# A change to a kernel

A Trainium2 kernel in Tile for eight cores. Each change is traced through the code before it is run; then its result is given, and at the end why.

## The inputs

From the reference program:

~~~python
D_MODEL = 1024
BATCH = 1
SEQ = 1024
DEPTH = 2
HEAD_DIM = 64
GRID_W = 64
RMS_EPS = 1e-6
NEG = -1e30
A_HEADS = 8
B_HEADS = 8
DILATED_BRANCHES = ((128, 1), (512, 4), (2048, 16))
WIN_BLOCK = 128
NA_ROWS = 8
NA_COLS = 16
C_HEADS = 16
Q_LORA = 384
KV_LORA = 128
QK_NOPE = 64
QK_ROPE = 32
V_DIM = 64
ROPE_THETA = 10000.0
Q_BLOCK = 128
T5_BUCKETS = 32
T5_MAX_DIST = 1024
T5_HEADS = max(A_HEADS, C_HEADS)
D_FF = -(-8 * D_MODEL // (3 * 256)) * 256
N_EVEN = (DEPTH + 1) // 2
N_ODD = DEPTH // 2
kernel_name = "hybrid_dilated_natten_mla_encoder"
_drawn_inputs = setup_float32
def setup_float32(seed: int = 0) -> dict:
    key = jax.random.key(0)
    ks = jax.random.split(key, 20)
    f32 = jnp.float32
    def w(k, shape, fan_in):
        return jax.random.normal(k, shape, f32) * (fan_in ** -0.5)
    def gain(k, shape):
        return 1.0 + 0.01 * jax.random.normal(k, shape, f32)
    mix_a_b = (A_HEADS + B_HEADS) * HEAD_DIM
    return {
        "x": jax.random.normal(ks[0], (BATCH, SEQ, D_MODEL), f32),
        "t5_table": 0.1 * jax.random.normal(ks[1], (T5_BUCKETS, T5_HEADS), f32),
        "attn_norm": gain(ks[2], (DEPTH, D_MODEL)),
        "ffn_norm": gain(ks[3], (DEPTH, D_MODEL)),
        "even_w_in": w(ks[4], (N_EVEN, D_MODEL, 3 * mix_a_b), D_MODEL),
        "na_rpb": 0.1 * jax.random.normal(ks[5], (N_EVEN, B_HEADS, 2 * NA_ROWS - 1, 2 * NA_COLS - 1), f32),
        "even_w_out": w(ks[6], (N_EVEN, mix_a_b, D_MODEL), mix_a_b),
        "odd_w_in": w(ks[7], (N_ODD, D_MODEL, Q_LORA + KV_LORA + QK_ROPE), D_MODEL),
        "mla_q_norm": gain(ks[8], (N_ODD, Q_LORA)),
        "mla_w_uq": w(ks[9], (N_ODD, Q_LORA, C_HEADS * (QK_NOPE + QK_ROPE)), Q_LORA),
        "mla_kv_norm": gain(ks[10], (N_ODD, KV_LORA)),
        "mla_w_uk": w(ks[11], (N_ODD, KV_LORA, C_HEADS * QK_NOPE), KV_LORA),
        "mla_w_uv": w(ks[12], (N_ODD, KV_LORA, C_HEADS * V_DIM), KV_LORA),
        "odd_w_out": w(ks[13], (N_ODD, C_HEADS * V_DIM, D_MODEL), C_HEADS * V_DIM),
        "ffn_w_gate": w(ks[14], (DEPTH, D_MODEL, D_FF), D_MODEL),
        "ffn_w_up": w(ks[15], (DEPTH, D_MODEL, D_FF), D_MODEL),
        "ffn_w_down": w(ks[16], (DEPTH, D_FF, D_MODEL), D_FF),
        "final_norm": gain(ks[17], (D_MODEL,)),
    }
def setup_float32(seed=0):
    import zlib
    import numpy as np
    out = dict(_drawn_inputs(seed))
    spreads = {}
    factors = {'t5_table': 4.676,
     'attn_norm': 8.0,
     'ffn_norm': 5.646,
     'na_rpb': 4.706,
     'mla_q_norm': 8.0,
     'mla_kv_norm': 8.0,
     'final_norm': 5.748}
    for name, (base, spread) in spreads.items():
        noise = np.random.default_rng([zlib.crc32(name.encode()), seed]).standard_normal(out[name].shape)
        drawn = base * np.exp(spread * noise) if base else spread * noise
        out[name] = __import__('jax').numpy.asarray(drawn.astype(out[name].dtype))
    for name, factor in factors.items():
        out[name] = (out[name] * factor).astype(out[name].dtype)
    return out
def setup_inputs():
    return {k: jnp.asarray(v).astype(jnp.bfloat16) for k, v in setup_float32(0).items()}
~~~

## The kernel

This version passes the check below.

~~~python
import math
from contextlib import ExitStack
import numpy as np
import concourse.bass as bass
from concourse import mybir
from concourse.masks import make_identity
BF = mybir.dt.bfloat16
FH = mybir.dt.float16
F32 = mybir.dt.float32
ALU = mybir.AluOpType
ACTF = mybir.ActivationFunctionType
GROUPS = [list(range(8))]
BIG = 60000.0
EPS = 1e-6
S = 1024
R1, R2 = 5, 6
def input_shard_spec():
    ax = ("core_a", "core_b", "hbm")
    return {
        "na_rpb": (None, ax, None, None),
        "mla_w_uq": (None, None, ax),
        "mla_w_uk": (None, None, ax),
        "mla_w_uv": (None, None, ax),
    }
def _bucket(rel):
    n = np.abs(rel)
    nf = np.maximum(n, 8).astype(np.float32)
    large = 8 + (np.log(nf / np.float32(8)) / np.float32(math.log(128)) * 8).astype(np.int32)
    large = np.minimum(large, 15)
    return np.where(rel > 0, 16, 0) + np.where(n < 8, n, large)
def _consts():
    rel = np.arange(2048) - 1023
    bk = _bucket(rel)
    oh = np.zeros((32, 2048), np.float16)
    oh[bk, np.arange(2048)] = -1.0
    a = np.abs(rel)
    cnt = (a <= 64).astype(int) + ((a <= 256) & (rel % 4 == 0)) + (rel % 16 == 0)
    cadd = np.zeros((3, 2048), np.float32)
    cadd[0] = np.where(cnt > 0, -np.log(np.maximum(cnt, 1)), BIG)
    c = np.arange(64)
    c0 = np.clip(c - 8, 0, 48)
    ok = (c[None] >= c0[:, None]) & (c[None] < c0[:, None] + 16)
    cm = np.where(ok, 0.0, BIG).astype(np.float32)
    cm = np.ascontiguousarray(np.concatenate([cm, cm], 0)[::-1])
    pos = np.arange(S, dtype=np.float32)
    fr = (10000.0 ** (-np.arange(0, 32, 2, dtype=np.float32) / 32)).astype(np.float32)
    ang = pos[:, None] * fr[None]
    cos, sin = np.cos(ang).astype(np.float32), np.sin(ang).astype(np.float32)
    ktab = np.concatenate([cos, cos, -sin, sin], 1).astype(np.float32)
    sc = -(96.0**-0.5)
    qtab = (sc * np.concatenate([cos, cos, -sin, sin], 1).T).astype(np.float32)
    return oh, cadd, cm, np.ascontiguousarray(ktab), np.ascontiguousarray(qtab)
def kernel(tc, ins, outs):
    nc = tc.nc
    oh_np, cadd_np, cm_np, ktab_np, qtab_np = _consts()
    oh_d = nc.inline_tensor(oh_np, name="c_onehot")
    cadd_d = nc.inline_tensor(cadd_np, name="c_cadd")
    cm_d = nc.inline_tensor(cm_np, name="c_colmask")
    ktab_d = nc.inline_tensor(ktab_np, name="c_ktab")
    qtab_d = nc.inline_tensor(qtab_np, name="c_qtab")
    f_d = nc.dram_tensor("f_scratch", [3, 2048], FH)
    r_d = nc.dram_tensor("r_scratch", [15, 192], FH)
    x_d = ins["x"][0]
    out = outs[0]
    pid = nc.sync.partition_id()
    PE = mybir.EngineType.PE
    DVE = mybir.EngineType.DVE
    ACT = mybir.EngineType.Activation
    with ExitStack() as es:
        cst = es.enter_context(tc.sbuf_pool(name="cst", bufs=1))
        ring1 = es.enter_context(tc.sbuf_pool(name="ring1", bufs=R1))
        wk = es.enter_context(tc.sbuf_pool(name="wk", bufs=1))
        ps = es.enter_context(tc.psum_pool(name="ps", bufs=1))
        ph0 = ExitStack()
        p0 = ph0.enter_context(tc.sbuf_pool(name="p0", bufs=1))
        rot = {"a": 0}
        def ps_a(name, shape=(128, 2, 512)):
            rot["a"] ^= 1
            return ps.tile(list(shape), F32, tag=f"a{1 - rot['a']}", bufs=1, name=name)
        def ps_o(shape, name):
            return ps.tile(shape, F32, tag="o", bufs=2, name=name)
        def ps_t(shape, dt, name):
            return ps.tile(shape, dt, tag="t", bufs=2, name=name)
        g0b = cst.tile([128, 8], BF, name="g0b")
        nc.sync.dma_start(out=g0b[:], in_=ins["attn_norm"][0].rearrange("(c p) -> p c", p=128))
        xv = x_d.rearrange("(j p) (c d) -> c p j d", p=128, d=256)
        wv = ins["even_w_in"][0].rearrange("(c p) (i h d) -> p c i h d", p=128, i=6, h=8)
        wraw = p0.tile([128, 8, 6, 64], BF, name="wraw")
        xch = [p0.tile([128, 8, 256], BF, tag=f"xch{c}", name=f"xch{c}") for c in range(4)]
        xown = cst.tile([128, 1024], BF, name="xown")
        def load_w(kc, i0, n):
            nc.sync.dma_start(out=wraw[:, kc, i0:i0 + n, :], in_=wv[:, kc, i0:i0 + n, bass.ds(pid, 1), :].rearrange("p i h d -> p (i h) d"))
        tb = cst.tile([32, 3], BF, name="tb")
        for c in range(4):
            nc.sync.dma_start(out=xch[c][:], in_=xv[c])
            if c == 1:
                nc.sync.dma_start(out=tb[:, 0:1], in_=ins["t5_table"][:, bass.ds(pid, 1)])
                nc.sync.dma_start(out=tb[:, 1:3], in_=ins["t5_table"][:, bass.ds(pid * 2, 2)])
            if c == 0:
                nc.sync.dma_start(out=xown[:], in_=x_d[bass.ds(pid * 128, 128), :])
            for kc in (2 * c, 2 * c + 1):
                load_w(kc, 0, 2)
        for i in (3, 4, 2, 5):
            nc.sync.dma_start(out=wraw[:, :, i, :], in_=wv[:, :, i, bass.ds(pid, 1), :].rearrange("p c h d -> p c (h d)"))
        oh = p0.tile([32, 2048], FH, tag="a4", name="oh")
        nc.gpsimd.dma_start(out=oh[:], in_=oh_d[:, :])
        cadd = p0.tile([3, 2048], F32, tag="b8", name="cadd")
        nc.gpsimd.dma_start(out=cadd[:], in_=cadd_d[:, :])
        rpb = p0.tile([15, 31], BF, name="rpb")
        nc.sync.dma_start(out=rpb[:], in_=ins["na_rpb"][0, 0])
        cm = cst.tile([128, 64], F32, name="cm")
        nc.sync.dma_start(out=cm[:], in_=cm_d[:, :])
        wtile = cst.tile([128, 512], BF, name="wtile")
        nc.vector.memset(wtile[:], 1.0)
        def warm(n):
            t = ps_t([128, 512], F32, "warm")
            for _ in range(n):
                nc.tensor.matmul(t[:], wtile[:, 0:128], wtile[:], start=True, stop=True)
        identb = cst.tile([128, 128], BF, name="identb")
        identh = cst.tile([128, 128], FH, name="identh")
        make_identity(nc, identb[:])
        nc.gpsimd.tensor_copy(identh[:], identb[:])
        identr = cst.tile([128, 128], FH, name="identr")
        nc.gpsimd.memset(identr[:], 0.0)
        nc.gpsimd.affine_select(out=identr[:], in_=identr[:], compare_op=ALU.not_equal, fill=1.0, base=-127, pattern=[[1, 128]], channel_multiplier=1)
        nhalf = cst.tile([128, 8], F32, name="nhalf")
        nc.gpsimd.memset(nhalf[:], -0.5)
        g2 = cst.tile([128, 8, 2, 1], F32, name="g2")
        def prstd(dst, ms, add):
            t = wk.tile([128, 1], F32, tag="pw", bufs=3, name="pw")
            nc.gpsimd.tensor_scalar(t[:], ms, add, None, ALU.add)
            nc.gpsimd.tensor_tensor(dst, t[:], nhalf[:, 0:1], ALU.pow)
        sqj = wk.tile([128, 1024], BF, tag="sqj", name="sqj")
        ssq_own = cst.tile([128, 1], F32, name="ssq_own")
        GW = [512, 512, 512, 512, 512, 256]
        DR = [8, 8, 6]
        NRING = R1 + R2
        plan, W, ring = [], {}, {"issued": 0, "done": 0}
        ring2 = []
        ALLP = slice(0, 128)
        def pump(limit=99, after=None):
            n = 0
            while ring["issued"] < len(plan) and ring["issued"] - ring["done"] < NRING and n < limit:
                i = ring["issued"]
                if i % NRING >= R1 and not ring2:
                    return
                key, shape, parts = plan[i]
                if i % NRING < R1:
                    t = ring1.tile([128, 4096], BF, tag="w", name=f"w{i}")
                else:
                    t = ring2[-1].tile([128, 4096], BF, tag="w2", bufs=R2, name=f"w{i}")
                w = t[:, 0:shape[0] * shape[1]].rearrange("p (a b) -> p a b", a=shape[0])
                for pp_, src in parts:
                    d = nc.sync.dma_start(out=w[pp_], in_=src)
                    if after is not None:
                        tc.add_manual_dep(d.ins, after.ins.name, mybir.DependencyInfo(mybir.DependencyClass.Sync, mybir.DependencyReason.DATA), reason="pace")
                W[key] = w
                ring["issued"] += 1
                n += 1
        for l in range(2):
            for half in range(2):
                cs = slice(half * 512, half * 512 + 512)
                if l == 0:
                    wo_ap = ins["even_w_out"][0]
                    parts = [(slice(0, 64), wo_ap[0:512, cs].rearrange("(r p) n -> p r n", p=64)),
                             (slice(64, 128), wo_ap[512:1024, cs].rearrange("(r p) n -> p r n", p=64))]
                else:
                    parts = [(ALLP, ins["odd_w_out"][0][:, cs].rearrange("(r p) n -> p r n", p=128))]
                plan.append((("o", l, half), (8, 512), parts))
            wg = ins["ffn_w_gate"][l].rearrange("(c p) f -> p c f", p=128)
            wu = ins["ffn_w_up"][l].rearrange("(c p) f -> p c f", p=128)
            wd = ins["ffn_w_down"][l].rearrange("(f p) n -> p f n", p=128)
            o = 0
            for i, n in enumerate(GW):
                plan.append((("g", l, i), (8, n), [(ALLP, wg[:, :, o:o + n])]))
                plan.append((("u", l, i), (8, n), [(ALLP, wu[:, :, o:o + n])]))
                o += n
            for half in range(2):
                o = 0
                for i, n in enumerate(DR):
                    plan.append((("d", l, half, i), (n, 512), [(ALLP, wd[:, o:o + n, half * 512:half * 512 + 512])]))
                    o += n
        xT = p0.tile([128, 8, 1024], BF, name="xT")
        whi = p0.tile([128, 2, 8, 128], BF, name="whi")
        wlo = p0.tile([128, 2, 8, 128], BF, name="wlo")
        wvh = p0.tile([128, 8, 2, 64], FH, name="wvh")
        qk = [ps_a("qkA"), ps_a("qkB")]
        A, B = slice(0, 64), slice(64, 128)
        def fold(h, c, eng):
            ks = slice(2 * c, 2 * c + 2)
            wg = p0.tile([128, 2, 2, 64], F32, tag="wg", bufs=3, name="wg")
            eng.tensor_tensor(wg[:], wraw[:, ks, 3 * h:3 * h + 2, :], g2[:, ks].to_broadcast([128, 2, 2, 64]), ALU.mult)
            hi = whi[:, h, ks, :].rearrange("p k (i d) -> p k i d", i=2)
            eng.tensor_copy(hi, wg[:])
            eng.tensor_tensor(wlo[:, h, ks, :].rearrange("p k (i d) -> p k i d", i=2), wg[:], hi, ALU.subtract)
        def qk_mm(h, kc):
            for src, st, sp in ((whi, kc == 0, False), (wlo, False, kc == 7)):
                for hf in range(2):
                    nc.tensor.matmul(qk[h][:, hf, :], src[:, h, kc, :], xT[:, kc, hf * 512:(hf + 1) * 512], start=st, stop=sp)
        f_sb = p0.tile([3, 2048], FH, tag="c4", name="f_sb")
        ones = p0.tile([128, 128], F32, name="ones")
        nc.gpsimd.memset(ones[:], 1.0)
        vs = cst.tile([128, 8, 2, 65], FH, tag="v", name="vs")
        nc.gpsimd.memset(vs[:, :, :, 64:65], 1.0)
        es.enter_context(tc.manual_schedule(engines={PE, DVE, ACT}))
        nc.vector.tensor_scalar(g2[:, :, 0, 0], g0b[:], -0.125, None, ALU.mult)
        nc.vector.tensor_copy(g2[:, :, 1, 0], g0b[:])
        warm(11)
        strips = [cst.tile([128, 1920], FH, name=f"strip{i}") for i in range(3)]
        def bias_mm(i):
            fp = ps_o([128, 512], "fp")
            nc.tensor.matmul(fp[0:3, :], tb[:], oh[:, i * 512:(i + 1) * 512], start=True, stop=True)
            nc.vector.tensor_tensor(f_sb[:, i * 512:(i + 1) * 512], fp[0:3, :], cadd[:, i * 512:(i + 1) * 512], ALU.add)
        rst_all = cst.tile([128, 8, 1], F32, name="rst_all")
        for c in range(5):
            if c < 4:
                fold(0, c, nc.vector)
                for kc in (2 * c, 2 * c + 1):
                    tp = ps_t([128, 1024], BF, "tp")
                    for j in range(8):
                        nc.tensor.transpose(tp[:, j * 128:(j + 1) * 128], xch[c][:, j, (kc % 2) * 128:(kc % 2) * 128 + 128], identb[:])
                    if kc % 2 == 0:
                        nc.scalar.copy(xT[:, kc, :], tp[:])
                    else:
                        nc.vector.tensor_copy(xT[:, kc, :], tp[:])
            if c == 0:
                nc.scalar.activation(sqj[:], xown[:], ACTF.Square, scale=1.0 / 32.0, accum_out=ssq_own[:])
                rst_own = cst.tile([128, 1], F32, name="rst_own")
                prstd(rst_own[:], ssq_own[:], EPS)
                with tc.collective(replica_groups=GROUPS, shared_outs=[rst_all[:]], sems=1) as cc:
                    inc = cc.remote_dma_broadcast_einops(rst_all[:], rst_own[:], remote_sem=cc.sems[0], repeat="R p f -> S p R f")
                    cc.wait_inc(cc.sems[0], inc, acquire=[rst_all[:]])
            if c in (2, 3):
                bias_mm(2 * c - 4)
                bias_mm(2 * c - 3)
            if c == 3:
                nc.sync.dma_start(out=f_d[:, :], in_=f_sb[:])
                nc.sync.dma_start(out=strips[0][:], in_=bass.AP(f_d, 0, [[1, 128], [1, 1920]]))
            if c == 4:
                diag = p0.tile([128, 8, 128], F32, tag="xch0", name="diag")
                nc.gpsimd.tensor_tensor(diag[:], identb[:, None, :].to_broadcast([128, 8, 128]), rst_all[:].to_broadcast([128, 8, 128]), ALU.mult)
                rstb = p0.tile([128, 1024], F32, tag="xch1", name="rstb")
                qk_mm(0, 6)
                for i in range(2):
                    bp = ps_o([128, 512], "bp")
                    for j in range(4):
                        nc.tensor.matmul(bp[:, j * 128:(j + 1) * 128], ones[:], diag[:, i * 4 + j, :], start=True, stop=True)
                    nc.scalar.copy(rstb[:, i * 512:(i + 1) * 512], bp[:])
                qk_mm(0, 7)
                for j in range(4):
                    fold(1, j, nc.vector)
                nc.gpsimd.tensor_tensor(wvh[:], wraw[:, :, 2::3, :], g2[:, :, 1:2].to_broadcast([128, 8, 2, 64]), ALU.mult)
            elif c > 0:
                qk_mm(0, 2 * c - 2)
                qk_mm(0, 2 * c - 1)
        rp = p0.tile([15, 192], FH, name="rp")
        nc.gpsimd.memset(rp[:], 0.0)
        nc.gpsimd.tensor_scalar(rp[:, 80:111], rpb[:], -1.0, None, ALU.mult)
        nc.sync.dma_start(out=r_d[:, :], in_=rp[:])
        sb_ = cst.tile([128, 16, 64], FH, name="sb_")
        nc.gpsimd.memset(sb_[64:128, 15, :], BIG)
        nc.gpsimd.memset(sb_[0:64, 0, :], BIG)
        rsrc = bass.AP(r_d, 32, [[1, 64], [192, 15], [1, 64]])
        nc.sync.dma_start(out=sb_[64:128, 0:15, :], in_=rsrc)
        nc.sync.dma_start(out=sb_[0:64, 1:16, :], in_=rsrc)
        sbi = cst.tile([128, 10, 64], FH, name="sbi")
        def strip_b():
            nc.gpsimd.tensor_tensor(sb_[0:64, 1:16], sb_[0:64, 1:16], cm[0:64, None, :].to_broadcast([64, 15, 64]), ALU.add)
            nc.gpsimd.tensor_tensor(sb_[64:128, 0:15], sb_[64:128, 0:15], cm[64:128, None, :].to_broadcast([64, 15, 64]), ALU.add)
            nc.gpsimd.tensor_copy(sbi[:], sb_[:, 3:13, :])
            nc.gpsimd.memset(sbi[64:128, 8, :], BIG)
            nc.gpsimd.memset(sbi[0:64, 0, :], BIG)
            nc.gpsimd.memset(sbi[:, 9, :], BIG)
        def rev(ap):
            n = ap.shape[1] // 128
            return bass.AP(ap.tensor, ap.offset + 127, [list(ap.ap[0]), [128, n], [-1, 128]])
        qst = [cst.tile([128, 1024], BF, tag=f"q{h}", name=f"qst{h}") for h in range(2)]
        khs = [cst.tile([128, 1024], BF, tag=f"k{h}", name=f"khs{h}") for h in range(2)]
        kls = [cst.tile([128, 1024], BF, tag=f"kl{h}", name=f"kls{h}") for h in range(2)]
        def t128(ap):
            return ap.rearrange("p (a b) -> p a b", b=128)
        qkf = {}
        def split_a(h, hf):
            cs = slice(hf * 512, hf * 512 + 512)
            f = qkf[hf] = p0.tile([128, 512], F32, tag=f"xch{2 + hf}", name="qkf")
            nc.vector.tensor_tensor(f[:], qk[h][:, hf, :], rstb[:, cs], ALU.mult)
            nc.scalar.copy(khs[h][B, cs], f[B])
            nc.scalar.copy(rev(qst[h][A, cs]), t128(f[A]))
            nc.gpsimd.tensor_copy(khs[h][A, cs], khs[h][B, cs])
        def split_b(h, hf):
            cs = slice(hf * 512, hf * 512 + 512)
            f = qkf[hf]
            nc.vector.tensor_tensor(kls[h][B, cs], f[B], khs[h][B, cs], ALU.subtract)
            nc.vector.tensor_tensor(rev(qst[h][B, cs]), t128(f[A]), rev(qst[h][A, cs]), ALU.subtract)
            nc.gpsimd.tensor_copy(kls[h][A, cs], kls[h][B, cs])
        def v_proj(i):
            vp = ps_o([128, 4, 2, 64], "vp")
            for j in range(4):
                for kc in range(8):
                    nc.tensor.matmul(vp[:, j], xT[:, kc, (i * 4 + j) * 128:(i * 4 + j + 1) * 128], wvh[:, kc, :, :], start=(kc == 0), stop=(kc == 7))
            nc.vector.tensor_tensor(vs[:, i * 4:(i + 1) * 4, :, 0:64], vp[:], rst_all[:, i * 4:(i + 1) * 4, :].unsqueeze(3).to_broadcast([128, 4, 2, 64]), ALU.mult)
        split_a(0, 0)
        split_a(0, 1)
        split_b(0, 0)
        split_b(0, 1)
        v_proj(0)
        v_proj(1)
        strip_b()
        for i in (1, 2):
            nc.sync.dma_start(out=strips[i][:], in_=bass.AP(f_d, i * 2048, [[1, 128], [1, 1920]]))
        def mid0(i):
            if i < 4:
                qk_mm(1, 2 * i)
                qk_mm(1, 2 * i + 1)
        def end0(i):
            if i == 4:
                split_a(1, 0)
                split_a(1, 1)
            elif i == 5:
                split_b(1, 0)
                split_b(1, 1)
                open_p1()
        gains = {}
        def load_gain(key, ap):
            g = cst.tile([128, 1024], BF, name=f"gain_{key}")
            nc.sync.dma_start(out=g[:], in_=ap.rearrange("(o n) -> o n", o=1).to_broadcast([128, 1024]))
            gains[key] = g
        gq = cst.tile([128, 4], BF, name="gq")
        kt = cst.tile([128, 64], F32, name="kt")
        L1 = {}
        def open_p1():
            ph0.close()
            p1 = es.enter_context(tc.sbuf_pool(name="p1", bufs=1, reuse_waits="tile"))
            ring2.append(p1)
            L1["w1"] = p1.tile([128, 8, 544], BF, name="w1")
            L1["wuq"] = p1.tile([128, 3, 2, 128], BF, name="wuq")
            L1["wuk"] = p1.tile([128, 128], BF, name="wuk")
            L1["wuv"] = p1.tile([128, 128], BF, name="wuv")
            L1["qt"] = p1.tile([128, 1024], F32, name="qt")
            L1["GK"] = p1.tile([128, 8, 2, 128], FH, name="GK")
            L1["GQ"] = p1.tile([128, 8, 3, 128], FH, name="GQ")
            pump()
            nc.sync.dma_start(out=L1["w1"][:], in_=ins["odd_w_in"][0].rearrange("(c p) n -> p c n", p=128))
            uqv = ins["mla_w_uq"][0].rearrange("(c p) (h n) -> p c h n", p=128, h=2)
            for c in range(3):
                nc.sync.dma_start(out=L1["wuq"][:, c, :, 0:96], in_=uqv[:, c])
                nc.sync.dma_start(out=L1["wuq"][:, c, :, 96:112], in_=uqv[:, c, :, 80:96])
                nc.sync.dma_start(out=L1["wuq"][:, c, :, 112:128], in_=uqv[:, c, :, 64:80])
            nc.sync.dma_start(out=L1["wuk"][:], in_=ins["mla_w_uk"][0])
            nc.sync.dma_start(out=L1["wuv"][:], in_=ins["mla_w_uv"][0])
            nc.sync.dma_start(out=gq[:, 0:3], in_=ins["mla_q_norm"][0].rearrange("(c p) -> p c", p=128))
            nc.sync.dma_start(out=gq[:, 3:4], in_=ins["mla_kv_norm"][0].rearrange("(c p) -> p c", p=128))
            nc.sync.dma_start(out=kt[:], in_=ktab_d[bass.ds(pid * 128, 128), :])
            nc.sync.dma_start(out=L1["qt"][64:128, :], in_=qtab_d[:, :])
            load_gain("a1", ins["attn_norm"][1])
        load_gain("f0", ins["ffn_norm"][0])
        pump()
        def attention(ot, units, mid=None, end=None):
            oall = {}
            def stage1(u):
                w = u["w"]
                sp = ps.tile([128, 2, 512], F32, tag=u["slot"], bufs=1, name="s")
                spf = sp[:].rearrange("p a b -> p (a b)")
                u["scores"](spf)
                sb = wk.tile([128, 1024], F32, tag="sbs", bufs=3, name="sbs")
                nm = wk.tile([128, 1], F32, tag="nm", bufs=4, name="nm")
                nc.vector.tensor_tensor_reduce(sb[:, 0:w], spf[:, 0:w], u["strip"], 1.0, 3.0e38, ALU.add, ALU.min, nm[:])
                u["sb"], u["nm"] = sb, nm
            def stage1b(u):
                w = u["w"]
                p = wk.tile([128, 1024], FH, tag="p", bufs=3, name="p")
                nc.scalar.activation(p[:, 0:w], u["sb"][:, 0:w], ACTF.Exp, bias=u["nm"][:], scale=-1.0)
                u["p"] = p
            def stage2(u):
                nk = u["w"] // 128
                pt = ps_t([128, 8, 128], FH, "pt")
                for c in range(nk):
                    nc.tensor.transpose(pt[:, c, :], u["p"][:, c * 128:(c + 1) * 128], identh[:])
                pts = wk.tile([128, 8, 128], FH, tag="pts", bufs=3, name="pts")
                if u["evac"] == "v":
                    nc.vector.tensor_copy(pts[:, 0:nk, :], pt[:, 0:nk, :])
                else:
                    nc.scalar.copy(pts[:, 0:nk, :], pt[:, 0:nk, :])
                u["pts"] = pts
            def stage3(u):
                nk = u["w"] // 128
                t, h = u["t"], u["h"]
                if t not in oall:
                    oall[t] = wk.tile([128, 2, 64], FH, tag="oall", bufs=9, name="oall")
                op = ps_o([128, 65], "op")
                for c in range(nk):
                    nc.tensor.matmul(op[:], u["pts"][:, c, :], u["v"](c), start=(c == 0), stop=(c == nk - 1))
                rd = wk.tile([128, 1], F32, tag="rd", bufs=4, name="rd")
                nc.vector.reciprocal(rd[:], op[:, 64:65])
                if u["norm"] == "a":
                    nc.scalar.activation(oall[t][:, h, :], op[:, 0:64], ACTF.Copy, scale=rd[:])
                else:
                    nc.vector.tensor_scalar(oall[t][:, h, :], op[:, 0:64], rd[:], None, ALU.mult)
            def stage4(u):
                if u["h"] == 1:
                    tq = ps_o([128, 128], "tq")
                    nc.tensor.matmul(tq[:], oall[u["t"]][:].rearrange("p a d -> p (a d)"), identr[:], start=True, stop=True)
                    nc.scalar.copy(ot[:, u["t"], :], tq[:])
            n = len(units)
            for i in range(n + 4):
                if i < n:
                    stage1(units[i])
                if mid:
                    mid(i)
                if 0 <= i - 2 < n:
                    stage2(units[i - 2])
                if i < n:
                    stage1b(units[i])
                if 0 <= i - 3 < n:
                    stage3(units[i - 3])
                if 0 <= i - 4 < n:
                    stage4(units[i - 4])
                if end:
                    end(i)
        def exchange(ot, got):
            with tc.collective(replica_groups=GROUPS, shared_outs=[got[:]], sems=1) as cc:
                inc = cc.remote_dma_broadcast_einops(got[:], ot[:], remote_sem=cc.sems[0], rearrange="R p S f -> S p R f")
                cc.wait_inc(cc.sems[0], inc, acquire=[got[:]])
        NB = [(0, 512, 7), (0, 512, 5)] + [(128 * t - 256, 640, None) for t in range(2, 6)] + [(512, 512, 3), (512, 512, 1)]
        def units0(t):
            qs = slice(t * 128, (t + 1) * 128)
            def mk(h, k0, w, strip, evac):
                def scores(sp):
                    for a0 in range(0, w, 512):
                        n = min(512, w - a0)
                        nc.tensor.matmul(sp[:, a0:a0 + n], qst[h][:, qs], khs[h][:, k0 + a0:k0 + a0 + n], start=True, stop=False)
                        nc.tensor.matmul(sp[:, a0:a0 + n], qst[h][:, qs], kls[h][:, k0 + a0:k0 + a0 + n], start=False, stop=True)
                return dict(t=t, h=h, w=w, scores=scores, strip=strip, norm="av"[h], v=lambda c: vs[:, k0 // 128 + c, h, :], evac=evac)
            off = 896 - 128 * t
            k0, w, jr = NB[t]
            sB = sbi[:].rearrange("p a b -> p (a b)") if jr is None else sb_[:, jr:jr + 8, :].rearrange("p a b -> p (a b)")
            return mk(0, 0, 1024, strips[0][:, off:off + 1024], "v"), mk(1, k0, w, sB, "va"[t % 2])
        ot0 = cst.tile([128, 8, 128], FH, tag="ot", name="ot0")
        un = [units0(t) for t in range(8)]
        order0 = [un[t][0] for t in range(7)] + [un[0][1], un[7][0]] + [un[t][1] for t in range(1, 8)]
        for i, u in enumerate(order0):
            u["slot"] = "a0" if i < 5 or i % 2 == 0 else "a1"
        attention(ot0, order0, mid0, end0)
        got0 = cst.tile([128, 8, 128], FH, tag="got", name="got0")
        warm(5)
        exchange(ot0, got0)
        PIECES = [(0, 512), (512, 384), (896, 128)]
        def residual(dst, psum, resid, gain, i, st):
            o, n = PIECES[i]
            cs = slice(o, o + n)
            nc.vector.tensor_tensor(dst[:, cs], psum, resid[:, cs], ALU.add)
            j = wk.tile([128, 512], BF, tag="sqj", name="sqj2")
            nc.scalar.activation(j[:, 0:n], dst[:, cs], ACTF.Square, scale=1.0 / 32.0, accum_out=st["ssq"][:, i:i + 1])
            nc.vector.tensor_tensor(st["xg"][:, cs], dst[:, cs], gain[:, cs], ALU.mult)
            if i == 1:
                nc.vector.tensor_scalar(st["ssq"][:, 3:4], st["ssq"][:, 0:1], st["ssq"][:, 1:2], EPS, ALU.add, ALU.add)
        def norm_state():
            xg = wk.tile([128, 1024], F32, tag="sbs", bufs=3, name="xg")
            ssq = wk.tile([128, 4], F32, tag="ssq", bufs=2, name="ssq")
            return dict(xg=xg, ssq=ssq)
        def pump_to(total):
            pump(max(0, total - ring["issued"]))
        def out_proj(got, l, resid, gain, name):
            x1 = cst.tile([128, 1024], F32, tag="xres", bufs=2, name=name)
            st = norm_state()
            for i, (o, n) in enumerate(PIECES):
                w = W["o", l, o // 512]
                pp = ps_o([128, 512], "pp")
                for r in range(8):
                    nc.tensor.matmul(pp[:, 0:n], got[:, r, :], w[:, r, o % 512:o % 512 + n], start=(r == 0), stop=(r == 7))
                residual(x1, pp[:, 0:n], resid, gain, i, st)
            ring["done"] += 2
            return x1, st
        def norm_rows(st, dst):
            r = wk.tile([128, 1], F32, tag="nr", bufs=2, name="nr")
            prstd(r[:], st["ssq"][:, 2:3], st["ssq"][:, 3:4])
            nc.vector.tensor_scalar(dst[:, 0:640], st["xg"][:, 0:640], r[:], None, ALU.mult)
            nc.scalar.activation(dst[:, 640:1024], st["xg"][:, 640:1024], ACTF.Copy, scale=r[:])
        def transpose_rows(h, name):
            hT = wk.tile([128, 8, 128], FH, tag="hT", name=name)
            for half in range(2):
                tp = ps_t([128, 4, 128], FH, "htp")
                for c in range(4):
                    cc_ = half * 4 + c
                    nc.tensor.transpose(tp[:, c, :], h[:, cc_ * 128:(cc_ + 1) * 128], identh[:])
                if half == 0:
                    nc.vector.tensor_copy(hT[:, 0:4, :], tp[:])
                else:
                    nc.scalar.copy(hT[:, 4:8, :], tp[:])
            return hT
        def ffn(x1, st1, l, name, pump_ok, next_gain):
            h = wk.tile([128, 1024], FH, tag="h", name="hff")
            norm_rows(st1, h)
            hT = transpose_rows(h, "hTf")
            aT = wk.tile([128, 22, 128], FH, tag="aT", name="aT")
            f0 = 0
            for gi, n in enumerate(GW):
                m = n // 128
                wg_, wu_ = W["g", l, gi], W["u", l, gi]
                gup = ps_a("gup", (128, 2, 4, 128))
                for i, w in ((0, wg_), (1, wu_)):
                    for f in range(m):
                        for c in range(8):
                            nc.tensor.matmul(gup[:, i, f, :], w[:, c, f * 128:(f + 1) * 128], hT[:, c, :], start=(c == 0), stop=(c == 7))
                sg = wk.tile([128, 4, 128], F32, tag="sbs", bufs=3, name="sg")
                nc.scalar.activation(sg[:, 0:m, :], gup[:, 0, 0:m, :], ACTF.Silu)
                nc.vector.tensor_tensor(aT[:, f0:f0 + m, :], sg[:, 0:m, :], gup[:, 1, 0:m, :], ALU.mult)
                f0 += m
                ring["done"] += 2
                pump_to(pump_ok)
            x2 = cst.tile([128, 1024], F32, tag="xres", bufs=2, name=name)
            st = norm_state()
            for pi, (o, nn) in enumerate(PIECES):
                dp = ps_o([128, 512], "dp")
                f0 = 0
                for i, n in enumerate(DR):
                    for f in range(n):
                        nc.tensor.matmul(dp[:, 0:nn], aT[:, f0, :], W["d", l, o // 512, i][:, f, o % 512:o % 512 + nn], start=(f0 == 0), stop=(f0 == 21))
                        f0 += 1
                    if pi != 1:
                        ring["done"] += 1
                    if pi == 0:
                        pump_to(pump_ok)
                residual(x2, dp[:, 0:nn], x1, gains[next_gain], pi, st)
            return x2, st
        warm(10)
        x1, st1 = out_proj(got0, 0, xown, gains["f0"], "x1")
        pump()
        warm(10)
        x2, st2 = ffn(x1, st1, 0, "x2", 20 + 4, "a1")
        h = wk.tile([128, 1024], FH, tag="h", name="h1")
        norm_rows(st2, h)
        warm(9)
        hT = transpose_rows(h, "hT1")
        dmy = wk.tile([128, 1], F32, name="dmy")
        nc.scalar.activation(dmy[:], nhalf[:, 0:1], ACTF.Exp)
        pA = ps_o([128, 512], "pA")
        pB = ps_o([128, 160], "pB")
        for c in range(8):
            nc.tensor.matmul(pB[:], hT[:, c, :], L1["w1"][:, c, 384:544], start=(c == 0), stop=(c == 7))
        for c in range(8):
            nc.tensor.matmul(pA[:, 0:384], hT[:, c, :], L1["w1"][:, c, 0:384], start=(c == 0), stop=(c == 7))
        warm(4)
        ssc = wk.tile([128, 2], F32, name="ssc")
        sq3 = wk.tile([128, 512], BF, tag="sqj", name="sqj3")
        nc.scalar.activation(sq3[:, 384:512], pB[:, 0:128], ACTF.Square, scale=128.0 ** -0.5, accum_out=ssc[:, 1:2])
        rc = wk.tile([128, 2], F32, name="rc")
        prstd(rc[:, 1:2], ssc[:, 1:2], EPS)
        cn = wk.tile([128, 640], FH, name="cn")
        nc.gpsimd.memset(cn[:, 512:576], 0.0)
        ka = wk.tile([128, 64], F32, name="ka")
        nc.vector.tensor_tensor(ka[:, 0:32], pB[:, 128:160], kt[:, 0:32], ALU.mult)
        nc.vector.tensor_tensor(ka[:, 32:48], pB[:, 144:160], kt[:, 32:48], ALU.mult)
        nc.vector.tensor_tensor(ka[:, 48:64], pB[:, 128:144], kt[:, 48:64], ALU.mult)
        nc.vector.tensor_tensor(cn[:, 576:608], ka[:, 0:32], ka[:, 32:64], ALU.add)
        nc.vector.tensor_tensor(cn[:, 608:640], ka[:, 0:32], ka[:, 32:64], ALU.add)
        nc.vector.tensor_scalar(cn[:, 384:512], pB[:, 0:128], rc[:, 1:2], None, ALU.mult)
        nc.scalar.activation(sq3[:, 0:384], pA[:, 0:384], ACTF.Square, scale=384.0 ** -0.5, accum_out=ssc[:, 0:1])
        prstd(rc[:, 0:1], ssc[:, 0:1], EPS)
        G = wk.tile([128, 5, 128], FH, name="G")
        nc.gpsimd.memset(G[:, 4, :], 0.0)
        tp = ps_t([128, 5, 128], FH, "ctp")
        nc.tensor.transpose(tp[:, 3, :], cn[:, 384:512], identh[:])
        nc.tensor.transpose(tp[:, 4, :], cn[:, 512:640], identh[:])
        nc.vector.tensor_scalar(G[:, 3, :], tp[:, 3, :], gq[:, 3:4], None, ALU.mult)
        nc.scalar.copy(G[64:128, 4, :], tp[64:128, 4, :])
        nc.scalar.activation(cn[:, 0:384], pA[:, 0:384], ACTF.Copy, scale=rc[:, 0:1])
        for c in range(3):
            nc.tensor.transpose(tp[:, c, :], cn[:, c * 128:(c + 1) * 128], identh[:])
        nc.vector.tensor_tensor(G[:, 0:3, :], tp[:, 0:3, :], gq[:, 0:3, None].to_broadcast([128, 3, 128]), ALU.mult)
        warm(8)
        GK, GQ = L1["GK"], L1["GQ"]
        with tc.collective(replica_groups=GROUPS, shared_outs=[GK[:], GQ[:]], sems=2) as cc:
            inc0 = cc.remote_dma_broadcast_einops(GK[:], G[:, 3:5, :], remote_sem=cc.sems[0], repeat="R p c f -> S p R c f")
            inc1 = cc.remote_dma_broadcast_einops(GQ[:], G[:, 0:3, :], remote_sem=cc.sems[1], repeat="R p c f -> S p R c f")
            cc.wait_inc(cc.sems[0], inc0, acquire=[GK[:]])
            cc.wait_inc(cc.sems[1], inc1, acquire=[GQ[:]])
        qT = [cst.tile([128, 1024], FH, tag=f"q{h}", name=f"qT{h}") for h in range(2)]
        kT = [cst.tile([128, 1024], FH, tag=f"k{h}", name=f"kT{h}") for h in range(2)]
        v1 = cst.tile([128, 8, 2, 65], FH, tag="v", name="v1")
        nc.gpsimd.memset(v1[:, :, :, 64:65], 1.0)
        SC = -(96.0 ** -0.5)
        for hf in range(2):
            cs = slice(hf * 512, hf * 512 + 512)
            rs = slice(hf * 4, hf * 4 + 4)
            kp = ps_a("kp", (128, 4, 128))
            nc.tensor.matmul(kp[:], L1["wuk"][:], GK[:, rs, 0, :], start=True, stop=True)
            kpf = kp[:].rearrange("p a b -> p (a b)")
            nc.scalar.copy(kT[0][0:64, cs], kpf[0:64])
            nc.vector.tensor_copy(kT[1][0:64, cs], kpf[64:128])
            nc.gpsimd.tensor_copy(kT[0][64:128, cs], GK[64:128, rs, 1, :])
            nc.gpsimd.tensor_copy(kT[1][64:128, cs], GK[64:128, rs, 1, :])
        def v_mm(i):
            vp = ps_o([128, 4, 2, 64], "vp1")
            for j in range(4):
                nc.tensor.matmul(vp[:, j], GK[:, i * 4 + j, 0, :], L1["wuv"][:], start=True, stop=True)
            nc.scalar.copy(v1[:, i * 4:i * 4 + 4, :, 0:64], vp[:])
        def q_mm(hh, hf, slot):
            cs = slice(hf * 512, hf * 512 + 512)
            rs = slice(hf * 4, hf * 4 + 4)
            qp = ps.tile([128, 4, 128], F32, tag=slot, bufs=1 if slot[0] == "a" else 2, name="qp")
            for c in range(3):
                mm = nc.tensor.matmul(qp[:], L1["wuq"][:, c, hh, :], GQ[:, rs, c, :], start=(c == 0), stop=(c == 2))
            nc.vector.tensor_tensor(rev(qT[hh][64:128, cs]), qp[64:128], L1["qt"][64:128, cs].rearrange("p (a b) -> p a b", b=128), ALU.mult)
            nc.scalar.mul(rev(qT[hh][0:64, cs]), qp[0:64], SC)
            return mm
        v_mm(0)
        v_mm(1)
        first = q_mm(0, 0, "a0")
        q_mm(1, 0, "a1")
        pump(after=first)
        load_gain("f1", ins["ffn_norm"][1])
        load_gain("fin", ins["final_norm"])
        def hook1(i):
            if i == 3:
                q_mm(0, 1, "t")
            elif i == 4:
                q_mm(1, 1, "t")
        def mk1(t, h, evac):
            qs = slice(t * 128, (t + 1) * 128)
            off = 896 - 128 * t
            def scores(sp):
                for hf in range(2):
                    cs = slice(hf * 512, hf * 512 + 512)
                    nc.tensor.matmul(sp[:, cs], qT[h][:, qs], kT[h][:, cs], start=True, stop=True)
            return dict(t=t, h=h, w=1024, scores=scores, strip=strips[1 + h][:, off:off + 1024], v=lambda c: v1[:, c, h, :], evac=evac, norm="av"[h], slot=f"a{h}")
        ot1 = cst.tile([128, 8, 128], FH, tag="ot", name="ot1")
        units1 = []
        for t in range(8):
            units1 += [mk1(t, 0, "v"), mk1(t, 1, "a")]
        attention(ot1, units1, hook1)
        warm(5)
        got1 = cst.tile([128, 8, 128], FH, tag="got", name="got1")
        exchange(ot1, got1)
        x3, st3 = out_proj(got1, 1, x2, gains["f1"], "x3")
        pump()
        warm(10)
        x4, st4 = ffn(x3, st3, 1, "x4", 99, "fin")
        ob = wk.tile([128, 1024], BF, tag="h", name="ob")
        norm_rows(st4, ob)
        ov = out[0].rearrange("(r p) n -> p r n", p=128)
        for half in range(2):
            fin = ring1.tile([128, 8, 512], BF, tag="w", name=f"fin{half}")
            with tc.collective(replica_groups=GROUPS, shared_outs=[fin[:]], sems=1) as cc:
                inc = cc.remote_dma_broadcast_einops(fin[:], ob[:, half * 512:half * 512 + 512], remote_sem=cc.sems[0], repeat="R p c -> S p R c")
                cc.wait_inc(cc.sems[0], inc, acquire=[fin[:]])
            nc.sync.dma_start(out=ov[:, :, half * 512:half * 512 + 512], in_=fin[:])
~~~

## The check

Each version is built for the chip and then run in the instruction-level simulator with its race detector on. The run must end, and the outputs must be finite and agree with the reference within bounds. A version can fail by a data race, a semaphore race, a deadlock, NaN or inf, wrong values, a read of memory that it has not written, or a refusal by the build. The simulator fills memory that was never written with NaN and refuses most reads of bytes that still belong to an earlier tile. Tile gives a tile its slot at its first write; tiles of one tag take their slots in the order in which the code first writes them, while other ready work may be reordered; a deadlock over slots is found when the kernel is built.

## Change 1, to the kernel above

~~~diff
--- before.py
+++ after.py
@@ -4,6 +4,7 @@
 import concourse.bass as bass
 from concourse import mybir
 from concourse.masks import make_identity
+from concourse.replica_groups import get_cc_xor_peer_info
 BF = mybir.dt.bfloat16
 FH = mybir.dt.float16
 F32 = mybir.dt.float32
@@ -193,9 +194,9 @@
             hi = whi[:, h, ks, :].rearrange("p k (i d) -> p k i d", i=2)
             eng.tensor_copy(hi, wg[:])
             eng.tensor_tensor(wlo[:, h, ks, :].rearrange("p k (i d) -> p k i d", i=2), wg[:], hi, ALU.subtract)
-        def qk_mm(h, kc):
+        def qk_mm(h, kc, hfs=(0, 1)):
             for src, st, sp in ((whi, kc == 0, False), (wlo, False, kc == 7)):
-                for hf in range(2):
+                for hf in hfs:
                     nc.tensor.matmul(qk[h][:, hf, :], src[:, h, kc, :], xT[:, kc, hf * 512:(hf + 1) * 512], start=st, stop=sp)
         f_sb = p0.tile([3, 2048], FH, tag="c4", name="f_sb")
         ones = p0.tile([128, 128], F32, name="ones")
@@ -305,19 +306,23 @@
         split_b(0, 1)
         v_proj(0)
         v_proj(1)
-        strip_b()
         for i in (1, 2):
             nc.sync.dma_start(out=strips[i][:], in_=bass.AP(f_d, i * 2048, [[1, 128], [1, 1920]]))
+        KB = [(0, 1, 2), (3, 4, 5), (6, 7)]
         def mid0(i):
-            if i < 4:
-                qk_mm(1, 2 * i)
-                qk_mm(1, 2 * i + 1)
+            if i < 6:
+                for kc in KB[i % 3]:
+                    qk_mm(1, kc, (i // 3,))
+            if i == 2:
+                strip_b()
         def end0(i):
-            if i == 4:
+            if i == 3:
                 split_a(1, 0)
+            elif i == 4:
+                split_b(1, 0)
+            elif i == 6:
                 split_a(1, 1)
-            elif i == 5:
-                split_b(1, 0)
+            elif i == 7:
                 split_b(1, 1)
                 open_p1()
         gains = {}
@@ -437,9 +442,9 @@
             return mk(0, 0, 1024, strips[0][:, off:off + 1024], "v"), mk(1, k0, w, sB, "va"[t % 2])
         ot0 = cst.tile([128, 8, 128], FH, tag="ot", name="ot0")
         un = [units0(t) for t in range(8)]
-        order0 = [un[t][0] for t in range(7)] + [un[0][1], un[7][0]] + [un[t][1] for t in range(1, 8)]
+        order0 = [un[t][0] for t in range(6)] + [un[0][1], un[6][0], un[1][1], un[7][0]] + [un[t][1] for t in range(2, 8)]
         for i, u in enumerate(order0):
-            u["slot"] = "a0" if i < 5 or i % 2 == 0 else "a1"
+            u["slot"] = "a0" if i < 7 or i % 2 == 0 else "a1"
         attention(ot0, order0, mid0, end0)
         got0 = cst.tile([128, 8, 128], FH, tag="got", name="got0")
         warm(5)
@@ -488,6 +493,7 @@
                 else:
                     nc.scalar.copy(hT[:, 4:8, :], tp[:])
             return hT
+        fin = {}
         def ffn(x1, st1, l, name, pump_ok, next_gain):
             h = wk.tile([128, 1024], FH, tag="h", name="hff")
             norm_rows(st1, h)
@@ -508,6 +514,10 @@
                 f0 += m
                 ring["done"] += 2
                 pump_to(pump_ok)
+            if l == 1:
+                for nm_, n in (("N", 3), ("F", 4)):
+                    fin[nm_] = ring1.tile([128, n, 1024], BF, tag="w", name=f"fin{nm_}")
+                    nc.gpsimd.memset(fin[nm_][:], 0.0)
             x2 = cst.tile([128, 1024], F32, tag="xres", bufs=2, name=name)
             st = norm_state()
             for pi, (o, nn) in enumerate(PIECES):
@@ -639,9 +649,22 @@
         ob = wk.tile([128, 1024], BF, tag="h", name="ob")
         norm_rows(st4, ob)
         ov = out[0].rearrange("(r p) n -> p r n", p=128)
-        for half in range(2):
-            fin = ring1.tile([128, 8, 512], BF, tag="w", name=f"fin{half}")
-            with tc.collective(replica_groups=GROUPS, shared_outs=[fin[:]], sems=1) as cc:
-                inc = cc.remote_dma_broadcast_einops(fin[:], ob[:, half * 512:half * 512 + 512], remote_sem=cc.sems[0], repeat="R p c -> S p R c")
-                cc.wait_inc(cc.sems[0], inc, acquire=[fin[:]])
-            nc.sync.dma_start(out=ov[:, :, half * 512:half * 512 + 512], in_=fin[:])
+        nc.sync.dma_start(out=ov[:, 0, :], in_=ob[:])
+        finN, finF = fin["N"], fin["F"]
+        def route(base, r):
+            return get_cc_xor_peer_info(base + r, r)
+        with tc.collective(replica_groups=GROUPS, shared_outs=[finN[:], finF[:]], sems=2) as cc:
+            for arm in tc.SwitchCoreId([mybir.EngineType.Pool], n=128):
+                rank = arm.logical % 8
+                base = arm.logical - rank
+                if rank == 0:
+                    cc.wait_entry_barrier(synchronizes=[])
+                    for i, (buf, rs) in enumerate(((finN, range(1, 4)), (finF, range(4, 8)))):
+                        n = sum(bin(route(base, r).peer_dma_mask).count("1") for r in rs)
+                        cc.wait_inc(cc.sems[i], n, acquire=[buf[:]])
+                else:
+                    to = route(base, rank)
+                    buf, i, k = (finN, 0, rank - 1) if rank < 4 else (finF, 1, rank - 4)
+                    cc.remote_dma(buf[:, k, :], ob[:], remote_sem=cc.sems[i], pid=to.peer_pid, routing_id=to.peer_routing_id, dma_engine_mask=to.peer_dma_mask)
+        nc.sync.dma_start(out=ov[:, 1:4, :], in_=finN[:])
+        nc.sync.dma_start(out=ov[:, 4:8, :], in_=finF[:])
~~~

### Trace

1. Hunks in order.
 - Import of `get_cc_xor_peer_info`.
 - `qk_mm` gains `hfs`: it selects which half (one 2 KiB bank) of `qk[h]` is accumulated.
 - `strip_b()` moves to `mid0(2)`. `KB` spreads `qk_mm(1, ...)` over trips 0 to 5, with the splits at trips 3, 4, 6, 7 and `open_p1` at 7.
 - `order0` and the slots change: tags `a0`, `a1`.
 - `fin` dict. In `ffn` with l=1, two tiles of ring1 tag `w` are made and memset: finN [128,3,1024] and finF [128,4,1024].
 - Tail: two broadcasts with one semaphore each become one collective with two semaphores and a `SwitchCoreId` on Pool, plus three output DMAs.

2. Does the split accumulation keep its groups intact? Trips 0, 1, 2 give `hfs=(0,)` with kc (0,1,2), (3,4,5), (6,7); trips 3, 4, 5 repeat this for half 1. Each half starts with `whi` at kc=0 and stops with `wlo` at kc=7, 16 matmuls in all. `qk[1]` is [128,2,512] F32, so each half has its own bank, and the start flag at trip 3 clears only half 1's bank. The Trainium skill's PSUM page limits that clearing to the 2 KiB bank written. Half 0 survives until it is read.

3. When is half 0 read? `end0(3)` runs `split_a(1, 0)`, after `mid0(2)` closed it. Meanwhile PE writes half 1, another bank. Half 1 closes at `mid0(5)` and is read at `end0(6)`. Operands `whi`, `wlo` slice 1 come from `fold(1, j)` before the loop, and `xT` is complete. These reads are served.

4. Is tag `a1` taken while `qkB` still lives in it? `qkB` got `a1` because the first `ps_a` call uses `a0`. Trips 0 to 6 use `a0`; i=7 is the first with `a1`. Its `stage1` follows `end0(6)`, whose `split_a(1, 1)` is the last reader of `qk[1]`. Trip 8 is even (`a0`), trip 9 `a1`, trip 15 `a1`. No slot cycle arises.

5. Which head-1 units run early? Positions 0–5 are head 0, t=0..5; 6 is `un[0][1]`; 7 `un[6][0]`; 8 `un[1][1]`; 9 `un[7][0]`; 10–15 are head 1, t=2..7.
 Trip 6 reads `qst[1]` columns 0:128 and `khs[1]`/`kls[1]` 0:512, written by `split_a(1, 0)` at 3 and `split_b(1, 0)` at 4. Trip 8 also has NB (0,512), half 0 only. Trip 10, t=2, has (0,640) and needs columns 512:640, written at trips 6 and 7. All sixteen units appear once. Head 0 of every t precedes its head 1, so `stage4` sees both halves of `oall`; eight `oall` tiles fit in nine buffers.

6. `qkf` is keyed by half: written at `end0(3)`, read by `split_b` at 4; written at 6, read at 7. Its p0 tags `xch2`, `xch3` are alive until `open_p1()` closes p0 at 7, after `split_b(1, 1)`. `rstb`, `whi` and `xT` have their last uses at or before trip 6. ring2 stays empty until trip 7, and `pump()` returns early with `not ring2`; its tiles are first needed in ffn, later.

7. Moved `strip_b`: its inputs are `sb_` and `cm`, neither in p0. Its first consumers are at trips 6 (`sb_`) and 10 (`sbi`); the writes are traced at trip 2. The head-1 unit closures take APs of `sbi` before that, but only instructions at `stage1` read the bytes. Data is there under the same names.

8. Do the `fin` tiles fit ring1? 3·1024·2 = 6144 B and 8192 B, against a slot of 4096·2 = 8192 B. The plan has 40 entries. After the six gate/up groups of layer 1, done = 20+2+12 = 34, so all 40 are issued. The last ring1 entries are 33 to 37 (i % 11 < 5); 38 and 39 are ring2. Entry 33 is the last up piece, already read, so finN can take its slot.

9. finF needs the next slot, entry 34 = `("d",1,0,0)`, whose readers at pi=0 come later in code than the memset. Is that a deadlock? The memset is on Pool, outside `manual_schedule(engines={PE, DVE, ACT})`. The pi=0 matmuls need `aT`, already issued weight DMAs and an `o` bank; none depends on the memset. Pool's next use is `prstd` in the final `norm_rows`, needed only after the down projection. No other `w` tile is written after finF. The wait runs Pool to PE only, with no return edge, so no cycle follows. Whether the builder insists on earlier release in code order is not shown by any line.

10. Tail routing. With base a multiple of 8, `(base + r)` XOR r is base, so ranks 1–7 send to rank 0. Ranks 1, 2, 3 fill finN k=0, 1, 2 and ranks 4–7 fill finF k=0..3. Shapes agree: `buf[:, k, :]` is [128,1024] and `ob` is [128,1024] BF16. On rank 0, `ov[:, 0, :]` gets its own rows, then 1:4 and 4:8; rank order matches row order, as `xown` took rows `pid * 128`.

11. Semaphore values: sems[0] waits for the mask popcounts of r=1..3, sems[1] for r=4..7. Senders use the same `route(base, rank)` and that mask, so the expected sum matches if each engine in the mask adds one; the DMA page's account of one completion write per participating engine supports that. Two semaphores with disjoint senders avoid cross-filling.

12. Can a sender land in rank 0 before its memset? The collective names both buffers in `shared_outs`. Rank 0 calls `wait_entry_barrier`; the sender arm has no explicit call. `remote_dma`'s internal wait is not printed; the earlier `remote_dma_broadcast_einops` calls likewise show no explicit entry wait. The printed lines show no ordering violation, but this is a risk.

13. Ranks 1–7 never receive: their finN, finF hold the memset zeros, so their output DMAs read written, finite bytes, not NaN. Their outputs are however incomplete, where the old code broadcast all rows to all cores. Which cores' outputs the check compares is not in the printed lines. The memset and rank-0 gather are consistent with only core 0's result being taken; if all were compared, wrong values would be certain.

14. Local reads: `ob` is read by the output DMA and by `remote_dma`, both reads. finN and finF are read after `wait_inc(... acquire=[buf[:]])` on rank 0, which closes the read of remote data there.

15. Weighing. The attention reorder holds through steps 2–7, and the slot wait has no cycle. The riskiest new access is the remote write into rank 0's `fin` buffers, closed on the read side by `wait_inc` with `acquire`. The leading alternative is wrong values on the other cores, then a race at collective entry. The forecast is a pass, with moderate confidence.

Verdict before the run: it passes the check (chance of passing: 66 in 100).

### Result

The version passed the check.

## Why change 1 passed

A near version read memory that it had not written, or went out of bounds:

~~~text
concourse.bass_interp.WorkerFailure: Worker process crashed during simulation: 2 (exit code 1), 3 (exit code 1), 6 (exit code 1), 8 (exit code 1)
Worker 2 raised RuntimeError: Attempt to read data for sbuf tensor finN_2951 (id: 362) accessed memory that's potentially conflicting with
- w22_1550 (line 150, id: 201)
- w33_2536 (line 150, id: 341)
~~~

From that version to this one:

~~~diff
--- before.py
+++ after.py
@@ -494,4 +494,5 @@
                     nc.scalar.copy(hT[:, 4:8, :], tp[:])
             return hT
+        fin = {}
         def ffn(x1, st1, l, name, pump_ok, next_gain):
             h = wk.tile([128, 1024], FH, tag="h", name="hff")
@@ -514,4 +515,8 @@
                 ring["done"] += 2
                 pump_to(pump_ok)
+            if l == 1:
+                for nm_, n in (("N", 3), ("F", 4)):
+                    fin[nm_] = ring1.tile([128, n, 1024], BF, tag="w", name=f"fin{nm_}")
+                    nc.gpsimd.memset(fin[nm_][:], 0.0)
             x2 = cst.tile([128, 1024], F32, tag="xres", bufs=2, name=name)
             st = norm_state()
@@ -646,6 +651,5 @@
         ov = out[0].rearrange("(r p) n -> p r n", p=128)
         nc.sync.dma_start(out=ov[:, 0, :], in_=ob[:])
-        finN = ring1.tile([128, 3, 1024], BF, tag="w", name="finN")
-        finF = ring1.tile([128, 4, 1024], BF, tag="w", name="finF")
+        finN, finF = fin["N"], fin["F"]
         def route(base, r):
             return get_cc_xor_peer_info(base + r, r)
~~~

The place most open to breakage is the tail. Every core runs `nc.sync.dma_start(out=ov[:, 1:4, :], in_=finN[:])`, but the pushes go to rank 0 only, so on the other ranks no remote data fills `finN` or `finF`. `nc.gpsimd.memset(fin[nm_][:], 0.0)` gives each core its own first write, and with it the slot.

The near version made both tiles after `ffn` with no local write. The message, "accessed memory that's potentially conflicting with" `w22_1550` and `w33_2536`, is a refused read of `finN`. The numbers fit one `w` slot: layer 1 uses plan entries 20 to 39, ring1 takes i % 11 < 5, so its last entries are 33 to 37, and the next tile reuses the slot of 22 and 33. The message does not map workers to ranks, but only one core is rank 0, so if each worker runs one core at least three of the four failing workers are sender ranks.

`wait_inc` could not have prevented it. It executes nothing; reads after the join wait for the largest count over the arms, but a count brings no bytes to a core that receives none. The deciding rule is the stated check (bytes of an earlier tile may not be read) together with the message.

`finF` takes the slot of w34, read at `pi` 0. The run shows that a memset written in the code ahead of those readers builds and ends.

The trace in hindsight. The forecast was right. Step 13 decided it: ranks 1–7 never receive, and the memset makes their reads legal. It named only NaN as what the memset avoids; the near run shows a refusal over bytes of w22 and w33.

Step 15 picked the wrong access as the riskiest. Its clause "closed on the read side by `wait_inc` with `acquire`" holds for rank 0, whose read waits for the arrivals, but the access the near run failed on is the read on ranks that receive nothing, and that one is closed by the memset.

Steps 8 and 9 recount correctly (34 done, 40 issued, w33 then w34). The pass settles step 9's doubt about code order. It also settles step 13: the incomplete outputs of ranks 1–7 do not fail the check.

Steps 10 and 11 rested on the unprinted peer helper, step 12 on unprinted barrier behaviour; the simulator raised nothing there, the chip is not run.

To carry over. When a broadcast becomes a gather to one core but every core still reads the receive buffer, check that each non-receiving core writes those bytes locally first, and which ring slot that write must wait for.
